# A change to a kernel

A Trainium2 kernel in raw Bass. Each change is traced through the code before it is run; then its result is given, and at the end why.

## The inputs

From the reference program:

~~~python
D_MODEL = 1024
BATCH = 1
SEQ = 256
DEPTH = 1
N_MOD = 6
EPS = 1e-6
GM_CHUNK = 128
GM_HEAD = 128
GM_GROUPS = D_MODEL // GM_HEAD
GM_WIDTH = GM_GROUPS * GM_HEAD
SSM_INNER = 2 * D_MODEL
SSM_HEAD_DIM = 64
SSM_HEADS = SSM_INNER // SSM_HEAD_DIM
SSM_GROUPS = 8
SSM_STATE = 128
SSM_CONV = 4
SSM_CHUNK = 128
CONV_DIM = SSM_INNER + 2 * SSM_GROUPS * SSM_STATE
D_FF = 4 * D_MODEL
IN_SIZES = (GM_WIDTH, GM_WIDTH, SSM_INNER, CONV_DIM, SSM_HEADS, D_MODEL, D_MODEL)
IN_WIDTH = sum(IN_SIZES)
DEPTH_2 = 2
N_MIXERS = 3
D_FF_2 = 2816
LN_EPS = 1e-5
DEEPNORM_ALPHA = (2 * DEPTH_2) ** 0.25
DEEPNORM_BETA = (8 * DEPTH_2) ** -0.25
A_HEADS = 8
A_HEAD_DIM = D_MODEL // A_HEADS
MOBA_BLOCK = 256
MOBA_TOPK = 3
MOBA_Q_CHUNK = 32
REL_BUCKETS = 32
REL_MAX_EXACT = REL_BUCKETS // 2
REL_MAX_DIST = 128
POOL_WINDOWS = (2, 4, 8, 16)
POOL_GROUP = D_MODEL // len(POOL_WINDOWS)
C_HEADS = 4
C_HEAD_DIM = D_MODEL // C_HEADS
C_CONV = 4
C_CHUNK = 64
_drawn_inputs = setup_inputs
def setup_inputs(seed=0):
    out = dict(first_inputs(seed))
    for name, value in second_inputs(seed + 1).items():
        if name != "x":
            out[name + "_2"] = value
    return out
def setup_inputs(seed=0):
    import zlib
    import numpy as np
    out = dict(_drawn_inputs(seed))
    spreads = {}
    factors = {'b_mod': 3.4,
     'gm_norm_w': 22.004,
     'gm_bs': 4.761,
     'conv_b': 8.0,
     'd_skip': 6.682,
     'ssm_norm_w': 6.571,
     'rel_bias_2': 4.799}
    for name, (base, spread) in spreads.items():
        noise = np.random.default_rng([zlib.crc32(name.encode()), seed]).standard_normal(out[name].shape)
        drawn = base * np.exp(spread * noise) if base else spread * noise
        out[name] = jnp.asarray(drawn.astype(out[name].dtype))
    for name, factor in factors.items():
        out[name] = (out[name] * factor).astype(out[name].dtype)
    return out
~~~

## The kernel

This version passes the check below. Parts that the changes do not touch are left out, as marked.

~~~python
import concourse.bass as bass
from concourse import mybir
from contextlib import ExitStack
F32 = mybir.dt.float32
F32R = mybir.dt.float32r
ACT = mybir.ActivationFunctionType
ALU = mybir.AluOpType
AX = mybir.AxisListType
P = 128
T = 256
TT = T // P
D = 1024
# ... lines 13 to 21 left out
HEADS = 8
HEAD_DIM = 128
SCALE = HEAD_DIM ** -0.5
SSM_HEADS = 32
HP = 64
COPY = 32
SSM_GROUPS = 8
# ... lines 29 to 33 left out
LEVEL = (0, 8, 14, 18)
BIAS_COLS = 2 * T
# ... lines 36 to 41 left out
MIDDLE = (
    [("v", 0, 1), ("v", 1, 1), ("u", 0, 1), ("u", 1, 0), ("u", 1, 1)]
    + two_panels("z", 0) + two_panels("xbc", 4) + two_panels("z", 1) + two_panels("xbc", 6) + two_panels("z", 2)
    + two_panels("xbc", 0) + two_panels("z", 3) + sum([two_panels("xbc", g) for g in (1, 2, 3, 5, 7)], [])
)
MOD_BEHIND = (2, 3, 4, 5, 6, 8, 9, 11, 13, 15, 17, 19, 20, 21, 23, 25)
def with_mod(panels):
    rows = []
    for n, panel in enumerate(panels):
        rows.append(panel)
        if n in MOD_BEHIND:
            k = MOD_BEHIND.index(n)
            rows.append(("mod", 4 + k // 2, k % 2))
    return rows
PLAN = (
    FRONT + with_mod(MIDDLE)
    + sum([two_panels(name, g) for name in ("gate_a", "gate_b", "branch_gm") for g in range(2)], [])
    + [("branch_ssm", g, p) for p in range(4) for g in range(2)]
# ... lines 60 to 62 left out
PLAN_BANKS = {
    ("v", 0): (0, 1), ("v", 1): (2, 4), ("u", 0): (5, 6), ("u", 1): (0, 1), ("z", 0): (2, 4), ("xbc", 4): (0, 1),
    ("z", 1): (2, 4), ("xbc", 6): (0, 1), ("z", 2): (2, 4), ("xbc", 0): (0, 1), ("z", 3): (2, 4),
    ("xbc", 1): (0, 1), ("xbc", 2): (2, 4), ("xbc", 3): (0, 1), ("xbc", 5): (2, 4), ("xbc", 7): (0, 1),
    ("gate_a", 0): (2, 0), ("gate_a", 1): (1, 2), ("gate_b", 0): (0, 1), ("gate_b", 1): (2, 0),
    ("branch_gm", 0): (1, 2), ("branch_gm", 1): (0, 1), ("branch_ssm", 0): (2, 4), ("branch_ssm", 1): (5, 6),
}
DENSE = [panel for panel in PLAN if panel[0] != "mod"]
MODS = len(PLAN) - len(DENSE)
STAGES = (
# ... lines 73 to 76 left out
    ("pool_in", 8, 2, "keep"), ("pool_group", 2, 2, "scale"), ("pool_out", 8, 2, "deep"),
    ("gu3", 8, 11, "glu"), ("down3", 22, 2, "deep"),
)
INDEX = {s[0]: n for n, s in enumerate(STAGES)}
# ... lines 81 to 86 left out
URGENT = ("add1", "deep", "keep", "scale")
# ... lines 88 to 96 left out
AT = {panel: n for n, panel in enumerate(DENSE)}
MOD_ORDER = [j for name, j, p in PLAN if name == "mod" and p == 0]
def previous_groups():
    holder, before_it = {}, {}
    for stage, g, p in DENSE:
        if p == 0:
            for h, bank in enumerate(PLAN_BANKS[stage, g]):
                before_it[stage, g, h] = holder.get(bank)
            for h, bank in enumerate(PLAN_BANKS[stage, g]):
# ... lines 106 to 111 left out
        GROUP_ORDER.setdefault(_stage, []).append(_g)
DENSE_ORDER = [(_stage, _g) for _stage, _g, _p in DENSE if _p == (3 if _stage == "branch_ssm" else 1)]
def taken_count(stage, g, h):
    return 2 * GROUP_ORDER[stage].index(g) + h + 1
# ... lines 116 to 121 stand in the diff
HEADS_TURNED = {2: (0,), 3: (1,), 4: (2,), 5: (3,), 6: (4,), 7: (5,), 8: (6,), 9: (7,)}
HEADS_SCORED = {0: (0, 1), 2: (2,), 3: (3,), 4: (4,), 5: (5,), 6: (6,), 7: (7,)}
HEADS_SUMMED = {4: (0,), 5: (1,), 6: (2,), 7: (3,), 9: (4,), 10: (5,), 11: (6, 7)}
# ... lines 125 to 130 left out
def two_blocks(nc, panels, x_in, c_in, cols_in, heads_in, ws_in, bs_in, wdt_in, rel_in, onehot_in, inv_in,
               skew, cum_rows, out):
    ctx = ExitStack()
    with ctx:
# ... lines 135 to 140 left out
        XS = sb("XS", [P, KD, 2, T])
# ... lines 142 to 166 left out
        v_nat = sb("v_nat", [P, KD, TT, P], F32, sgu)
# ... lines 168 to 187 left out
        xbc = sb("xbc", [P, 32, T], F32, phase)
        c_r = sb("c_r", [P, KD, COPY], F32, phase)
        cb = sb("cb", [P, 2, 3 * P], F32, phase)
        dtv = sb("dtv", [P, 5, TT, 32], F32, phase)
# ... lines 192 to 198 left out
        rows = sb("rows", [P, ROW_SLOTS, 6 * P], F32, phase)
# ... lines 200 to 212 left out
        v_tok = sb("v_tok", [P, TT, D], F32, attn)
# ... lines 214 to 228 left out
        banks = ctx.enter_context(nc.psum_tensor("banks", [P, 2 * BANKS, CHUNK], F32))
# ... lines 230 to 232 left out
        rows_landed = [sem(f"rows_landed_{r}") for r in range(ROW_SLOTS)]
# ... lines 234 to 241 left out
        S = {n: sem(n) for n in (
            "x_loaded params_loaded c_loaded late_loaded consts_ready c_silu c_zero "
            "v_folded x_folded rel_hi rel_split v_log mod_used mod_summed mod_rowed mod_turned mod_taken ws_loaded dt_got silu_done mix_sum "
# ... lines 245 to 251 stand in the diff
            "conv_first conv_tap tiny_set v_copied s_done s_biased s_max p_exp p_norm "
            "pt_done pt_copied o_done o_hi o_lo "
            "pool_hi pool_lo pool_f pads_clear pool_block pool_kept pool_y_hi pool_y_lo inv_loaded x_stored").split()}
        block = ctx.enter_context(nc.Block())
        xb = XS[:, :, 0, :]
        sq = XS[:, :, 1, :]
        causal = part[:, :, :].rearrange("p a t -> p (a t)")[:, 0:3 * P]
        ev8 = ev[:, :, :, :].rearrange("p a b t -> p (a b) t")
        def mod_bank(j):
            k = MOD_ORDER.index(j)
            return MOD_AT[k % 2 if k < 4 else 0]
        def decay(n):
            flat = ev[:, :, :, :].rearrange("p a b t -> p (a b t)")
            return flat[:, n % 2 * 6 * P:(n % 2 + 1) * 6 * P]
        def mod_rows(j):
            k = MOD_ORDER.index(j)
# ... lines 268 to 309 left out
        def bank_count(s, b):
            return (BANKS - 1) * NORMED.index(STAGES[s][0]) + b + 1
# ... lines 312 to 322 left out
        def raw_place(q):
            whole = PLAN.index(DENSE[q]) if q < len(DENSE) else q + MODS
# ... lines 325 to 363 left out
        def _(sp):
# ... lines 365 to 371 left out
            for q in range(RAW, len(PLAN) + RAW):
                name, g, p = PLAN[q - RAW]
                if name == "mod" and MOD_ORDER.index(g) < ROWS:
                    sp.wait_ge(S["mod_used"], 2 * MOD_ORDER.index(g) + p + 1)
                elif name == "mod":
                    sp.wait_ge(S["mod_summed"], 2 * (MOD_ORDER.index(g) - ROWS) + p + 1)
                else:
                    sp.wait_ge(panel_lo, 2 * (AT[name, g, p] + 1))
# ... lines 380 to 389 left out
            for g in range(4):
                sp.wait_ge(S["norm_x"], KD * 5 + 2 * (g + 1))
                two = slice(2 * g, 2 * g + 2)
                sp.dma_start(out[:, two, :], xb[:, two, :]).then_inc(S["x_stored"], 16)
            sp.wait_ge(S["x_stored"], 64)
        @block.gpsimd
        def _(pool):
# ... lines 397 to 411 left out
            pool.wait_ge(half_used, 2 * AT["u", 0, 0])
            pool.dma_start(ws[:, :, :], ws_in).then_inc(S["ws_loaded"], 16)
            pool.memset(bs[:, :], 0.0).then_inc(S["bs_clear"], 1)
            pool.wait_ge(S["bs_clear"], 1)
# ... lines 416 to 423 left out
            pool.tensor_copy(ones_r[:, :], ones[0:33, :]).then_inc(S["bs_rounded"], 1)
            pool.tensor_copy(bs_r[:, :], bs[:, :]).then_inc(S["bs_rounded"], 1)
            pool.wait_ge(S["bs_rounded"], 2)
            pool.tensor_tensor(bs_r[32:33, :], bs[32:33, :], bs_r[32:33, :], ALU.subtract).then_inc(S["bs_split"], 1)
            pool.wait_ge(S["bs_split"], 1)
            pool.wait_ge(S["squares"], 2 * KD)
            pool.tensor_tensor(sq[:, 0:4, :], sq[:, 0:4, :], sq[:, 4:8, :], ALU.add).then_inc(S["v_folded"], 1)
            pool.wait_ge(S["v_folded"], 1)
            pool.tensor_tensor(sq[:, 0:2, :], sq[:, 0:2, :], sq[:, 2:4, :], ALU.add).then_inc(S["v_folded"], 1)
            def gating(m):
                pool.wait_ge(S["y_skip"], m + 1)
                pool.tensor_tensor(xbc[:, m, :], xbc[:, m, :], z_t[:, m, :], ALU.mult).then_inc(S["y_gated"], 1)
            def y_lo(g):
                two = slice(2 * g, 2 * g + 2)
# ... lines 438 to 443 stand in the diff
            pool.wait_ge(S["cum_copied"], 1)
            pool.dma_start(cum_rows, cum_row[:, :]).then_inc(S["cum_stored"], 16)
            pool.wait_ge(S["cum_stored"], 16)
            for n in range(ROW_SLOTS):
# ... lines 448 to 451 left out
            diagonal = causal.rearrange("p (a i) -> p a i", i=P)[:, 0:3:2, :]
            pool.affine_select(out=diagonal, in_=diagonal, compare_op=ALU.is_ge, fill=0.0, base=0,
                               pattern=[[0, 2], [1, P]], channel_multiplier=-1).then_inc(S["causal_set"], 1)
# ... lines 455 to 472 stand in the diff
            skewed = skew.rearrange("q n -> (q n)")[P - 1:P - 1 + P * row].rearrange("(q n) -> q n", n=row)
            for h in range(HEADS):
                pool.dma_start(near[:, h, :], skewed[:, h * BIAS_COLS:h * BIAS_COLS + T]).then_inc(S["near_loaded"], 16)
            def add_first_group(n):
                k = n - 2
                done = BANKS * SUMMED_AHEAD.index(NORMED[k])
# ... lines 479 to 482 left out
                for b in range(1, 5):
# ... lines 484 to 487 left out
                    pool.tensor_tensor(total, XS[:, 0, :, :] if b == 1 else total, XS[:, b, :, :], ALU.add)\
# ... lines 489 to 492 left out
            for i in range(6):
# ... lines 494 to 501 left out
                for m in range(KD if i < 5 else 0):
                    at = COLS["ln_b"] + KD * i + m
                    pool.tensor_scalar(xb[:, m, :], xb[:, m, :], cols[:, at:at + 1], None, ALU.add)\
                        .then_inc(S["norm_x"], 1)
        @block.tensor
        def _(pe):
# ... lines 508 to 651 left out
            def stats(n, mean, stage=None):
                b = stat_bank(stage)
                if stage in NORMED:
# ... lines 655 to 677 left out
                    pe.matmul(square_at, mean_w[:, :], sq[:, KD - 1, :], start=False, stop=True).then_inc(S["stat_sums"], 1)
# ... lines 679 to 681 left out
                pe.matmul(banks[:, b, T:2 * T], mean_w[:, :], sq[:, 1, :], start=False, stop=True)                    .then_inc(S["stat_sums"], 1)
# ... lines 683 to 716 left out
            def dt_projection():
                pe.wait_ge(S["wdt_lo"], 1)
# ... lines 719 to 725 left out
                last.then_inc(S["dt_raw"], 1)
# ... lines 727 to 742 left out
            def v_mixed(j):
# ... lines 744 to 746 left out
                pe.wait_ge(S["bs_split"], 1)
# ... lines 748 to 755 left out
            def running_sums():
                a_v = dtv[:, 3, :, :]
                pe.wait_ge(S["dt_a"], 1)
# ... lines 759 to 764 left out
                pe.matmul(second, a_v[:, 0, :], ones[:, :].unsqueeze(1).to_broadcast([P, 2, P]), start=True, stop=False)
                pe.matmul(second, a_v[:, 1, :], tri[:, :].unsqueeze(1).to_broadcast([P, 2, P]),
                          start=False, stop=True).then_inc(S["cum_done"], 1)
            def normed_x(k):
                pe.wait_ge(S["norm_lo"], k + 1)
            plan_half(AT["v", 0, 0], 0, H, normed_x)
            mod_panel(3, 0)
            plan_half(AT["v", 0, 0], 1, H, normed_x)
            mod_panel(3, 1)
            for half in range(2):
                plan_half(AT["v", 1, 0], half, H)
            mod_columns(3)
            plan_half(AT["u", 0, 0], 0, H)
            mod_columns(1)
            plan_half(AT["u", 0, 0], 1, H)
            turned = 4
            for stage, g, p in PLAN[PLAN.index(("v", 0, 1)):PLAN.index(("gate_a", 0, 0))]:
                if stage == "mod":
                    continue
                q = AT[stage, g, p]
                plan_half(q, 0, H, normed_x if (stage, g) == ("v", 0) else None)
                if turned < 12 and PLAN.index(("mod", MOD_ORDER[turned], 1)) < PLAN.index((stage, g, p)):
# ... lines 787 to 798 left out
                if after == ("xbc", 4, 0):
                    v_turned(3)
                if after == ("xbc", 4, 1):
# ... lines 802 to 808 left out
            B = xbc[:, 16:24, :]
            C = xbc[:, 24:32, :]
            def scores_and_tokens(g):
                if g:
                    pe.wait_ge(S["cb_copied"], g)
# ... lines 814 to 818 left out
                for t in range(TT):
                    for m in range(2):
                        last = pe.transpose(banks[:, 4, (2 * t + m) * P:(2 * t + m + 1) * P],
                                            xbc[:, 2 * g + m, t * P:t * P + P], ident[:, :])
                last.then_inc(S["xt_done"], 1)
            def head_outputs(n):
                g = n // 2
                pe.wait_ge(S["m_done"], n + 1)
                pe.wait_ge(S["xdt_done"], 2 * (g + 1))
                if n >= 2:
                    pe.wait_ge(S["y_skip"], n - 1)
                m_of = decay(n)
                for r in range(2):
                    to = banks[HP * r:HP * r + HP, output_bank(n), 0:T]
                    cut = slice((n % 2 * 2 + r) * HP, (n % 2 * 2 + r + 1) * HP)
                    pe.matmul(to, xdt(g, 0)[:, cut], m_of[:, r * 3 * P:r * 3 * P + T], start=True, stop=False)
                    last = pe.matmul(to[:, P:T], xdt(g, 1)[:, cut], m_of[:, r * 3 * P + T:(r + 1) * 3 * P],
                                     start=False, stop=True)
                last.then_inc(S["y_done"], 1)
            def group_sums(g):
                pe.wait_ge(S["y_added"], g + 1)
                if g:
                    pe.wait_ge(S["y_var"], g)
                pe.matmul(banks[:, 3, 0:T], gmean_w[:, :], sq[:, 2 * (g % 2), :], start=True, stop=True)\
                    .then_inc(S["y_sums"], 1)
            pe.wait_ge(S["cum_copied"], 1)
            pe.wait_ge(S["cum_got"], 1)
            pe.wait_ge(S["mod_taken"], 12)
            pe.wait_ge(S["silu_done"], SSM_GROUPS - 1)
            for n in range(PAIRS):
                if n == 8:
                    pe.wait_ge(S["silu_done"], SSM_GROUPS)
                if n % 2 == 0:
                    scores_and_tokens(n // 2)
                for q, half in fill_halves(n):
                    plan_half(q, half, YA if DENSE[q][0] == "branch_gm" else H)
                if n % 2 == 0 and n >= 4:
# ... lines 856 to 872 stand in the diff
            stage_k8("ff1", H, norm_block(1), hi_block(1))
            stage_long("ff2", HH, 32, operand_of("ff1", 4))
            stats(3, False, "ff2")
# ... lines 876 to 886 left out
            def value_half(g, p, half):
# ... lines 888 to 891 left out
                for t in range(TT):
                    to, tokens = banks[:, value_bank(g, t), :], slice(t * P, t * P + P)
                    for c in (2 * half, 2 * half + 1):
                        k, w = 4 * p + c, slice(c * CHUNK, c * CHUNK + CHUNK)
# ... lines 896 to 990 left out
        def _(act):
# ... lines 992 to 998 left out
            def square(s, g, b):
# ... lines 1000 to 1003 left out
                act.activation(sq[:, BANKS * g + b, :], xb[:, BANKS * g + b, :], ACT.Square).then_inc(S["squares"], 1)
# ... lines 1005 to 1023 left out
            def relu2_post(s, g, G):
                need(act, operand_lo, before("operand", s) + g - 1)
                products_done(s, g)
                act.activation(ev[:, G, :, :], group_banks(G), ACT.Relu).then_inc(activated, 1)
# ... lines 1028 to 1046 left out
            def border_root(n, mean, stage_name):
                if mean:
                    act.wait_ge(S["mean_sum"], n - 3)
                    act.activation(st[:, 3, :], banks[:, stat_bank(stage_name), 0:T], ACT.Square).then_inc(S["stat_mean"], 1)
# ... lines 1051 to 1055 left out
                act.activation(st[:, 2, :], st[:, 1, :], ACT.Exp, scale=-0.5).then_inc(S["stat_root"], 1)
# ... lines 1057 to 1082 left out
            act.activation(wdt_r[:, :, 0, :], wdt[:, :, :], ACT.Copy).then_inc(S["wdt_hi"], 1)
            def split_half(q, half):
                split(q, *raw_place(q), halves=(half,))
            def x_rounded(blocks):
                for m in blocks:
                    act.wait_ge(S["norm_y"], m + 1)
                    act.activation(H[:, m, 0, :], ev8[:, m, :], ACT.Identity, bias=mod[:, m:m + 1])\
# ... lines 1090 to 1099 left out
            def bank_ready(stage, g, h):
                if h == 0:
                    act.wait_ge(first_bank_done, DENSE_ORDER.index((stage, g)) + 1)
                else:
                    act.wait_ge(half_used, 2 * AT[stage, g, 1] + 2)
            def evict(dest, func, stage, g, h, scale=1.0):
                bank_ready(stage, g, h)
                at = BANKS * g + 2 * h
                act.activation(dest[:, at:at + 2, :].rearrange("p b t -> p (b t)"), banks[:, PLAN_BANKS[stage, g][h], :],
                               func, scale=scale).then_inc(half_taken[stage], 1)
            def v_squares(g, h):
                act.wait_ge(half_taken["v"], taken_count("v", g, h))
                at = BANKS * g + 2 * h
                act.activation(sq[:, at:at + 2, :], v_t[:, at:at + 2, :], ACT.Square).then_inc(S["squares"], 2)
            def first_taps(g, h):
                n = GROUP_ORDER["xbc"].index(g)
                need(act, S["silu_done"], n - 1)
                bank_ready("xbc", g, h)
                for b in (2 * h, 2 * h + 1):
                    m = BANKS * g + b
                    w, c0 = COLS["conv_w"] + CONV * m + CONV - 1, COLS["conv_b"] + m
                    act.activation(ev[:, n % 2, b, :], banks[:, PLAN_BANKS["xbc", g][h], b % 2 * T:b % 2 * T + T],
                                   ACT.Identity, bias=cols[:, c0:c0 + 1], scale=cols[:, w:w + 1])\
                        .then_inc(S["conv_first"], 1)
            def conv_silu(n):
                g = GROUP_ORDER["xbc"][n]
                if g == 2:
                    act.wait_ge(S["mod_turned"], len(MOD_ORDER) - 1)
                act.wait_ge(half_taken["xbc"], 2 * n + 2)
                act.activation(by_group(xbc[:, :, :])[:, g, :, :], ev[:, n % 2, :, :], ACT.Silu).then_inc(S["silu_done"], 1)
# ... lines 1130 to 1136 left out
            def logs_and_roots():
                act.preload_act_table_set("natural_log_exp_and_others")
                act.activation(ea[:, :], heads[:, 1, :], ACT.Exp).then_inc(S["dt_ea"], 1)
                act.wait_ge(S["dt_y"], 1)
                act.activation(dtv[:, 0, :, :], dtv[:, 0, :, :], ACT.Exp).then_inc(S["dt_exp"], 1)
# ... lines 1142 to 1144 left out
                act.activation(st[:, 2, :], st[:, 1, :], ACT.Exp, scale=-0.5).then_inc(S["stat_root"], 1)
            def dt_log():
                act.wait_ge(S["dt_one"], 1)
                act.activation(dtv[:, 0, :, :], dtv[:, 0, :, :], ACT.Ln).then_inc(S["dt_ln"], 1)
            owed = None
            for q in range(AT["u", 0, 0], FILL):
# ... lines 1151 to 1153 left out
                if after == ("xbc", 4, 0):
                    for j in range(3):
                        copy_turned(j)
                if after == ("xbc", 4, 1):
                    copy_turned(3)
                if after == ("z", 2, 1):
                    act.wait_ge(S["cum_done"], 1)
                    act.activation(cum_row[:, :], banks[0:32, 6, 0:3 * P], ACT.Copy).then_inc(S["cum_copied"], 1)
                for half in range(2):
# ... lines 1163 to 1169 left out
                    if ends and name == "xbc":
# ... lines 1171 to 1177 left out
                if ends and name == "xbc":
                    owed = GROUP_ORDER["xbc"].index(g)
# ... lines 1180 to 1184 left out
                    sgu_rounded(0)
                    sgu_rounded(1)
                if after == ("z", 1, 1):
                    sgu_rounded(2)
# ... lines 1189 to 1200 stand in the diff
                    act.wait_ge(S["y_sums"], m // 2 - 1)
                act.activation(sq[:, m % 4, :], xbc[:, m, :], ACT.Square).then_inc(S["y_sq"], 1)
            def y_roots(first, count):
                act.wait_ge(S["y_var"], first + count)
                at = first % 4
                if first == 0:
                    act.preload_act_table_set("natural_log_exp_and_others")
                act.activation(st[:, at:at + count, :], st[:, at:at + count, :], ACT.Ln).then_inc(S["y_log"], count)
                act.wait_ge(S["y_log"], first + count)
                act.activation(st[:, at:at + count, :], st[:, at:at + count, :], ACT.Exp, scale=-0.5)\
                    .then_inc(S["y_root"], count)
            def y_hi(g):
# ... lines 1213 to 1218 stand in the diff
                    y_square(n - 2)
                for q, half in fill_halves(n):
                    split_half(q + SPLIT, half)
                    name, g, p = DENSE[q]
                    if p == 1 and half == 1 and name in ("gate_a", "gate_b"):
                        for h in range(2):
                            evict(gate_a if name == "gate_a" else gate_b, ACT.Tanh, name, g, h, 0.5)
                if n == 11:
                    y_roots(0, 4)
                if n >= 13:
                    y_hi(n - 13)
            y_hi(3)
            y_square(PAIRS - 2)
            y_square(PAIRS - 1)
            y_roots(4, 2)
            for q in range(AT["branch_ssm", 0, 0], len(DENSE)):
                name, g, p = DENSE[q]
                n = q - AT["branch_ssm", 0, 0]
                for half in range(2):
                    split_half(q + SPLIT, half)
                for half in range(2):
                    if p == 3:
                        view = MX[:, BANKS * g + 2 * half:BANKS * g + 2 * half + 2, 0, :]
# ... lines 1242 to 1251 stand in the diff
            stage("ff1", relu2_post)
            stage("ff2", squares_post)
            border_root(3, False, "ff2")
            norm_rounded(2, xb, None, "ff2")
            norms = [3]
            def layer_norm(stage_name, last=False):
# ... lines 1258 to 1261 left out
                else:
                    for m in range(KD):
                        act.wait_ge(S["norm_y"], KD * norms[0] + m + 1)
                        act.activation(xb[:, m, :], xb[:, m, :], ACT.Identity, bias=cols[:, at + m:at + m + 1])\
# ... lines 1266 to 1274 left out
            def exps(h):
                act.wait_ge(S["s_max"], h + 1)
                pr = probs[:, h % 4, :]
                act.activation(pr[:, 0:P], pr[:, 0:P], ACT.Exp, bias=sm[:, h, 2:3], accum_out=sm[:, h, 4:5])\
                    .then_inc(S["p_exp"], 1)
                act.activation(pr[:, P:3 * P], pr[:, P:3 * P], ACT.Exp, bias=sm[:, h, 3:4], accum_out=sm[:, h, 5:6])\
# ... lines 1281 to 1289 left out
            for i in range(14):
# ... lines 1291 to 1294 left out
                if i in (3, 7):
                    for t in range(TT):
# ... lines 1297 to 1302 left out
            for b in range(BANKS):
# ... lines 1304 to 1307 left out
                act.activation(sq[:, b, :], xb[:, b, :], ACT.Square).then_inc(S["squares"], 1)
# ... lines 1309 to 1328 left out
            def pool_rounded(n):
                b = (slice(BANKS, KD), slice(2, 4), slice(0, 2))[n]
                act.wait_ge(S["pool_f"], n + 1)
                act.activation(PG[:, b, 0, :], pooled[:, b, :], ACT.Copy).then_inc(S["pool_hi"], 1)
            def pool_scaled(n):
                act.wait_ge(half_used, 2 * POOLED + n + 1)
                for b in range(BANKS):
                    at = COLS["pool_scale"] + BANKS * (1 - n) + b
                    act.activation(H[:, BANKS * n + b, 0, :], banks[:, pool_bank(n, b), 0:T], ACT.Copy,
                                   scale=cols[:, at:at + 1]).then_inc(S["pool_y_hi"], 1)
# ... lines 1339 to 1358 left out
        def _(vec):
# ... lines 1360 to 1409 left out
            def relu2_post(s, g, G):
                vec.wait_ge(activated, before("activated", s) + g + 1)
                vec.tensor_tensor(ev[:, G, :, :], group_banks(G), ev[:, G, :, :], ALU.mult).then_inc(taken, 1)
# ... lines 1413 to 1430 left out
            def last_group(name, g, G, new_x):
                alone = name in SUMMED_AHEAD
                adds = {3: (5,)} if alone else {1: (1, 2), 2: (3,), 3: (4,), 4: (5,)} if name == "att_out" else {2: (4,), 3: (5,)}
                for b in range(BANKS + 1):
                    if b == BANKS - 1 and alone:
                        vec.wait_ge(S["norm_part"], BANKS * SUMMED_AHEAD.index(name) + BANKS)
# ... lines 1437 to 1466 left out
            def variance(n, mean, eps, stage=None):
# ... lines 1468 to 1475 left out
                elif stage in NORMED:
                    vec.tensor_scalar(st[:, 1, :], banks[:, b + 1, 0:T], eps, None, ALU.add).then_inc(S["stat_var"], 1)
                else:
                    vec.tensor_scalar(st[:, 1, :], banks[:, b, T:2 * T], eps, None, ALU.add).then_inc(S["stat_var"], 1)
# ... lines 1480 to 1482 left out
            def apply_norm(k, dest, scale, bias, stage_name, mean=False, operand=True):
                def scaled(m):
                    if mean:
                        vec.wait_ge(S["norm_centred"], KD * (k - 3) + m + 1)
                    vec.scalar_tensor_tensor(dest[:, m, :], xb[:, m, :], scale[:, m:m + 1], st[:, 2, :], ALU.mult,
                                             ALU.mult).then_inc(S["norm_y"], 1)
# ... lines 1489 to 1511 left out
            def mod_rowed(j):
                vec.wait_ge(S["mod_used"], 2 * MOD_ORDER.index(j) + 2)
                vec.tensor_copy(mod_rows(j), banks[:, mod_bank(j), :]).then_inc(S["mod_rowed"], 1)
            def mod_sums(j, p):
                q, k = PLAN.index(("mod", j, p)), MOD_ORDER.index(j)
# ... lines 1517 to 1520 left out
                for c in range(4):
                    weights, by = raw[:, q % RAW, c * CHUNK:c * CHUNK + CHUNK], c_r[:, 4 * p + c, 0:1]
                    if c == 0 and p == 0:
                        step(vec.tensor_scalar(to, weights, by, None, ALU.mult))
                    elif c < 3:
                        step(vec.scalar_tensor_tensor(to, weights, by, to, ALU.mult, ALU.add))
                    else:
                        vec.scalar_tensor_tensor(to, weights, by, to, ALU.mult, ALU.add).then_inc(S["mod_summed"], 1)
                vec.wait_ge(S["mod_summed"], 2 * (k - ROWS) + p + 1)
            def mod_column(j):
                at = 4 * j
                to, bias = mod[:, at:at + 4], cols[:, COLS["b_mod"] + at:COLS["b_mod"] + at + 4]
                vec.wait_ge(S["mod_turned"], MOD_ORDER.index(j) + 1)
                if j in (2, 3, 8, 9):
                    ins = vec.scalar_tensor_tensor(to, banks[:, mod_bank(j), 0:4], 1.0, bias, ALU.add, ALU.add)
                else:
                    ins = vec.tensor_tensor(to, banks[:, mod_bank(j), 0:4], bias, ALU.add)
                ins.then_inc(S["mod_taken"], 1)
            def x_scaled(m):
                vec.scalar_tensor_tensor(ev8[:, m, :], xb[:, m, :], mod[:, KD + m:KD + m + 1], st[:, 2, :], ALU.mult,
                                         ALU.mult).then_inc(S["norm_y"], 1)
            def x_rest(b):
                vec.wait_ge(S["norm_hi"], b + 1)
                vec.scalar_tensor_tensor(H[:, b, 1, :], ev8[:, b, :], mod[:, b:b + 1], H[:, b, 0, :], ALU.add,
# ... lines 1545 to 1562 left out
            step(vec.tensor_tensor(sq[:, 0:4, :], sq[:, 0:4, :], sq[:, 4:8, :], ALU.add))
            vec.tensor_tensor(sq[:, 0:2, :], sq[:, 0:2, :], sq[:, 2:4, :], ALU.add).then_inc(S["x_folded"], 1)
# ... lines 1565 to 1582 left out
            vec.wait_ge(S["wdt_hi"], 1)
            vec.tensor_tensor(wdt_r[:, :, 1, :], wdt[:, :, :], wdt_r[:, :, 0, :], ALU.subtract).then_inc(S["wdt_lo"], 1)
# ... lines 1585 to 1596 left out
            scratch, y_v, dt_v, a_v, ncum = (dtv[:, n, :, :] for n in range(5))
            def dt_argument():
                vec.wait_ge(S["dt_raw"], 1)
                raw_dt = banks[:, 7, 0:P].rearrange("p (t a h) -> p t a h", t=TT, a=2)
                step(vec.tensor_copy(scratch, raw_dt[:, :, 1, :]))
                step(vec.tensor_tensor(y_v, raw_dt[:, :, 0, :], scratch, ALU.add))
                step(vec.tensor_tensor(y_v, y_v, heads[:, 0, :].unsqueeze(1).to_broadcast([P, TT, 32]), ALU.add))
                vec.scalar_tensor_tensor(scratch, y_v, -1.0, y_v, ALU.mult, ALU.min).then_inc(S["dt_y"], 1)
                vec.wait_ge(S["dt_y"], 1)
                vec.engine_nop().then_inc(S["dt_got"], 1)
            def dt_plus_one():
                vec.wait_ge(S["dt_exp"], 1)
                vec.tensor_scalar(scratch, scratch, 1.0, None, ALU.add).then_inc(S["dt_one"], 1)
            def dt_and_a():
                vec.wait_ge(S["dt_ln"], 1)
                step(vec.scalar_tensor_tensor(dt_v, y_v, 0.0, scratch, ALU.max, ALU.add))
                vec.wait_ge(S["dt_ea"], 1)
                vec.scalar_tensor_tensor(a_v, dt_v, -1.0, ea[:, :].unsqueeze(1).to_broadcast([P, TT, 32]),
                                         ALU.mult, ALU.mult).then_inc(S["dt_a"], 1)
            def running_sums():
                vec.wait_ge(S["cum_done"], 1)
                vec.tensor_scalar(ncum, banks[:, 5, 0:64].rearrange("p (t h) -> p t h", t=TT), -1.0, None, ALU.mult)\
                    .then_inc(S["cum_got"], 1)
            def v_normed():
                vec.wait_ge(S["stat_root"], 2)
                for m in range(KD):
                    at = COLS["gm_norm"] + m
                    vec.scalar_tensor_tensor(v_t[:, m, :], v_t[:, m, :], cols[:, at:at + 1], st[:, 2, :], ALU.mult,
                                             ALU.mult).then_inc(S["sgu_vn"], 1)
            def sgu_gated(j):
                two = slice(2 * j, 2 * j + 2)
                vec.wait_ge(S["sgu_mix"], j + 1)
                mixed = banks[:, (6, 7, 5, 6)[j], :].rearrange("p (m t) -> p m t", m=2)
                vec.tensor_tensor(u_t[:, two, :], mixed, u_t[:, two, :], ALU.mult).then_inc(S["sgu_y"], 1)
            def sgu_rest(j):
                two = slice(2 * j, 2 * j + 2)
                vec.wait_ge(S["sgu_hi"], j + 1)
                vec.tensor_tensor(YA[:, two, 1, :], u_t[:, two, :], YA[:, two, 0, :], ALU.subtract).then_inc(S["sgu_lo"], 1)
            def other_taps(g, h):
                n = GROUP_ORDER["xbc"].index(g)
                bank = PLAN_BANKS["xbc", g][h]
                for tap in range(CONV - 2, -1, -1):
# ... lines 1639 to 1643 left out
                    for b in (2 * h, 2 * h + 1):
                        w = COLS["conv_w"] + CONV * (BANKS * g + b) + tap
                        last = vec.scalar_tensor_tensor(ev[:, n % 2, b, back:T], banks[:, bank, b % 2 * T:b % 2 * T + T - back],
                                                        cols[:, w:w + 1], ev[:, n % 2, b, back:T], ALU.mult, ALU.add)
                    last.then_inc(S["conv_tap"] if tap else half_taken["xbc"], 1)
            turned = 4
            for q in range(AT["u", 0, 0], FILL):
                name, g, p = DENSE[q]
                after = (name, g, p)
                place = PLAN.index(after)
# ... lines 1654 to 1661 left out
                for half in range(2):
                    split_half(q + SPLIT, half)
                    if name == "xbc" and p == 1:
                        other_taps(g, half)
                    if half == 0 and turned < 12 and PLAN.index(("mod", MOD_ORDER[turned], 1)) < place:
# ... lines 1667 to 1679 left out
                if after == ("xbc", 6, 0):
                    sgu_rest(2)
                    sgu_rest(3)
                if after == ("z", 2, 1):
                    running_sums()
# ... lines 1685 to 1698 stand in the diff
                    vec.wait_ge(S["m_done"], 2 * (g - 1))
                vec.tensor_tensor(cb[:, g % 2, :], banks[:, 6, 0:3 * P], causal, ALU.mult).then_inc(S["cb_copied"], 1)
            def tokens_times_dt(g):
# ... lines 1702 to 1704 left out
                for t in range(TT):
                    vec.tensor_tensor(xdt(g, t).rearrange("p (h d) -> p h d", h=4),
                                      banks[:, 4, t * T:t * T + T].rearrange("p (h d) -> p h d", h=4),
                                      dtv[:, 2, t, 4 * g:4 * g + 4].unsqueeze(2).to_broadcast([P, 4, HP]),
                                      ALU.mult).then_inc(S["xdt_done"], 1)
            def skip(m):
                at = COLS["d_skip"] + m
# ... lines 1712 to 1721 stand in the diff
                    vec.wait_ge(S["y_f"], 2 * (g - 3))
                vec.tensor_scalar(st[:, g % 4, :], banks[:, 3, 0:T], EPS, None, ALU.add).then_inc(S["y_var"], 1)
            def y_normed(g):
                vec.wait_ge(S["y_root"], g + 1)
                for m in (2 * g, 2 * g + 1):
                    at = COLS["ssm_norm"] + m
                    vec.scalar_tensor_tensor(xbc[:, m, :], xbc[:, m, :], cols[:, at:at + 1], st[:, g % 4, :],
                                             ALU.mult, ALU.mult).then_inc(S["y_f"], 1)
            def half_banks(stage, g, h):
                return banks[:, PLAN_BANKS[stage, g][h], :].rearrange("p (b t) -> p b t", t=T)
            def bank_ready(stage, g, h, panels):
                if h == 0:
                    vec.wait_ge(first_bank_done, DENSE_ORDER.index((stage, g)) + 1)
                else:
                    vec.wait_ge(half_used, 2 * AT[stage, g, panels - 1] + 2)
            def gate_times(g, h):
                two = slice(BANKS * g + 2 * h, BANKS * g + 2 * h + 2)
                vec.wait_ge(half_taken["gate_a"], taken_count("gate_a", g, h))
                bank_ready("branch_gm", g, h, 2)
                vec.scalar_tensor_tensor(gate_a[:, two, :], gate_a[:, two, :], 1.0, half_banks("branch_gm", g, h),
                                         ALU.add, ALU.mult).then_inc(half_taken["branch_gm"], 1)
            def mixed(g, h):
                two = slice(BANKS * g + 2 * h, BANKS * g + 2 * h + 2)
                vec.wait_ge(half_taken["gate_b"], taken_count("gate_b", g, h))
                bank_ready("branch_ssm", g, h, 4)
                vec.scalar_tensor_tensor(ev8[:, two, :], gate_b[:, two, :], 1.0, half_banks("branch_ssm", g, h),
                                         ALU.add, ALU.mult).then_inc(half_taken["branch_ssm"], 1)
                vec.wait_ge(half_taken["branch_ssm"], 2 * g + h + 1)
                vec.tensor_tensor(ev8[:, two, :], ev8[:, two, :], gate_a[:, two, :], ALU.add).then_inc(S["mix_sum"], 1)
            def mixed_rest(g, h):
                two = slice(BANKS * g + 2 * h, BANKS * g + 2 * h + 2)
                vec.wait_ge(operand_hi, 2 * g + h + 1)
                vec.scalar_tensor_tensor(MX[:, two, 1, :], ev8[:, two, :], 0.5, MX[:, two, 0, :], ALU.mult, ALU.subtract)\
# ... lines 1755 to 1761 stand in the diff
                if n % 2 == 0:
                    causal_scores(n // 2)
# ... lines 1764 to 1773 stand in the diff
                    if p == 1 and half == 1 and name == "branch_gm":
                        for h in range(2):
                            gate_times(g, h)
                if n >= 12:
# ... lines 1778 to 1798 stand in the diff
                        mixed_rest(g, half)
            stage_x("out", gated_x(16))
            variance(2, False, EPS, "out")
# ... lines 1802 to 1821 left out
            def biased_scores(h):
# ... lines 1823 to 1826 left out
                vec.scalar_tensor_tensor(pr[:, 0:P], b[:, 0:P], SCALE, near[:, h, P:T], ALU.mult, ALU.add)\
                    .then_inc(S["s_biased"], 1)
                vec.scalar_tensor_tensor(pr[:, P:3 * P], b[:, P:3 * P], SCALE, near[:, h, :], ALU.mult, ALU.add)\
# ... lines 1830 to 1834 left out
                vec.tensor_scalar(sm[:, h, 2:4], sm[:, h, 0:2], -1.0, None, ALU.mult).then_inc(S["s_max"], 1)
            def normed_probs(h):
# ... lines 1837 to 1839 left out
                vec.tensor_scalar(pr[:, 0:P], pr[:, 0:P], sm[:, h, 6:7], None, ALU.mult)
                vec.tensor_scalar(pr[:, P:3 * P], pr[:, P:3 * P], sm[:, h, 7:8], None, ALU.mult).then_inc(S["p_norm"], 1)
# ... lines 1842 to 1867 left out
            def doubled(w, first, last):
                reach = 2 ** w
                here = pw[:, LEVEL[w] + first - 2 * w:LEVEL[w] + last - 2 * w, :]
# ... lines 1871 to 1874 left out
                step(vec.tensor_tensor(here[:, :, PAD:], there[:, :, PAD:], there[:, :, PAD - reach:PAD + T - reach], ALU.add))
            def pool_means(*pairs):
                edge = max(WINDOWS)
                vec.wait_ge(S["inv_loaded"], 16)
                for w in pairs:
                    b, sums = slice(2 * w, 2 * w + 2), pw[:, LEVEL[w]:LEVEL[w] + 2, PAD:]
                    mark(vec.tensor_tensor(pooled[:, b, 0:edge], sums[:, :, 0:edge],
                                           inv[:, w, :].unsqueeze(1).to_broadcast([P, 2, edge]), ALU.mult))
                    step(vec.scalar_tensor_tensor(pooled[:, b, edge:T], sums[:, :, edge:T], 1.0 / WINDOWS[w],
                                                  pu[:, b, PAD + edge:], ALU.mult, ALU.subtract))
                b = slice(2 * pairs[0], 2 * pairs[-1] + 2)
                vec.tensor_tensor(pooled[:, b, 0:edge], pooled[:, b, 0:edge], pu[:, b, PAD:PAD + edge], ALU.subtract)\
                    .then_inc(S["pool_f"], 1)
            def pool_rest(n):
                b = (slice(BANKS, KD), slice(2, 4), slice(0, 2))[n]
# ... lines 1890 to 1928 left out
def kernel(**inputs):
# ... lines 1930 to 1940 left out
    u, v, z, xbc, dt, ga, gb = np.split(w_in, np.cumsum([D, D, 2 * D, 4 * D, SSM_HEADS, D])[:], axis=1)
# ... lines 1942 to 1991 left out
    args = [nc.dram_tensor(n, a.shape, F32, kind="ExternalInput").ap() for n, a in arrays.items()]
    args.append(nc.dram_tensor("bias_rows", (P, HEADS * BIAS_COLS), F32).ap())
    args.append(nc.dram_tensor("cum_rows", (SSM_HEADS, 3 * P), F32).ap())
    args.append(nc.dram_tensor("out_t", (P, KD, T), F32, kind="ExternalOutput").ap())
# ... lines 1996 to 1998 left out
~~~

## The check

Each version is built for the chip and then run in the instruction-level simulator with its race detector on. The run must end, and the outputs must be finite and agree with the reference within bounds. A version can fail by a data race, a semaphore race, a deadlock, NaN or inf, wrong values, a read of memory that it has not written, or a refusal by the build. The simulator fills memory that was never written with NaN and refuses most reads of bytes that still belong to an earlier tile.

## Change 1, to the kernel above

~~~diff
--- before.py
+++ after.py
@@ -116,6 +116,7 @@
 PAIRS = 2 * SSM_GROUPS
 FILL = AT["gate_a", 0, 0]
 ROW_SLOTS = 2
+HIDDEN_BEHIND = (0, 1, 3, 4)
 def fill_halves(n):
     first = 3 * (n // 2) + (2 if n % 2 else 0)
     return [(FILL + k // 2, k % 2) for k in range(first, first + (1 if n % 2 else 2))]
@@ -245,7 +246,7 @@
             "norm_whole stat_log mean_sum x_early squares stat_sums stat_var stat_root stat_mean norm_part norm_centred norm_y norm_hi norm_lo norm_x "
             "ident_r_ready "
             "sgu_vn sgu_vt sgu_vcopy sgu_mix sgu_y sgu_hi sgu_lo ws_masked "
-            "wdt_hi wdt_lo dt_raw dt_y dt_exp dt_one dt_ln dt_ea dt_a bs_clear bs_rounded bs_split y_log cum_done cum_got cum_copied cum_stored decay_args "
+            "wdt_hi wdt_lo dt_raw dt_y dt_exp dt_one dt_ln dt_ea dt_a bs_clear bs_rounded bs_split y_log cum_done cum_got cum_copied cum_stored "
             "cb_done cb_copied xt_done xdt_done exp_done causal_clear causal_set m_done y_done y_skip "
             "y_gated y_sq y_added y_sums y_var y_root y_f y_hi y_lo "
             "rel_loaded rel_masked rev_done rev_copied rev_other rev_stored near_loaded "
@@ -438,6 +439,10 @@
                 pool.wait_ge(S["y_hi"], g + 1)
                 pool.tensor_tensor(YB[:, two, 1, :], xbc[:, two, :], YB[:, two, 0, :], ALU.subtract)\
                     .then_inc(S["y_lo"], 1)
+            def squares_added(g):
+                at = 2 * (g % 2)
+                pool.wait_ge(S["y_sq"], 2 * (g + 1))
+                pool.tensor_tensor(sq[:, at, :], sq[:, at, :], sq[:, at + 1, :], ALU.add).then_inc(S["y_added"], 1)
             def rows_in(n):
                 pair = cum_rows[2 * n:2 * n + 2, :].rearrange("(o h) t -> o (h t)", o=1)
                 pool.dma_start(rows[:, n % ROW_SLOTS, :], pair.to_broadcast([P, 6 * P])).then_inc(rows_landed[n % ROW_SLOTS], 16)
@@ -455,18 +460,19 @@
             for n in range(PAIRS):
                 if n >= 2:
                     gating(n - 2)
-                pool.wait_ge(S["exp_done"], n + 1)
                 if n + ROW_SLOTS < PAIRS:
+                    pool.wait_ge(S["exp_done"], 4 * (n + 1))
                     rows_in(n + ROW_SLOTS)
-                pool.wait_ge(S["cb_copied"], n // 2 + 1)
-                two = decay(n).rearrange("p (r i) -> p r i", r=2)
-                pool.tensor_tensor(two, two, cb[:, n // 2 % 2, :].unsqueeze(1).to_broadcast([P, 2, 3 * P]),
-                                   ALU.mult).then_inc(S["m_done"], 1)
+                if n >= 4 and n % 2 == 0:
+                    squares_added((n - 4) // 2)
                 if n >= 13:
                     y_lo(n - 13)
             gating(PAIRS - 2)
+            squares_added(SSM_GROUPS - 2)
             gating(PAIRS - 1)
-            for g in range(3, SSM_GROUPS):
+            y_lo(3)
+            squares_added(SSM_GROUPS - 1)
+            for g in range(4, SSM_GROUPS):
                 y_lo(g)
             pool.wait_ge(half_used, 2 * FIRST_PANEL[INDEX["out"]])
             row = HEADS * BIAS_COLS - 1
@@ -856,17 +862,18 @@
                     group_sums((n - 4) // 2)
                 if n:
                     head_outputs(n - 1)
-            head_outputs(PAIRS - 1)
             for q in range(AT["branch_ssm", 0, 0], len(DENSE)):
                 p = DENSE[q][2]
+                n = q - AT["branch_ssm", 0, 0]
+                if n == 1:
+                    pe.wait_ge(S["y_skip"], PAIRS - 1)
                 for half in range(2):
                     pe.wait_ge(S["y_lo"], 2 * p + half + 1)
                     plan_half(q, half, YB)
-                n = q - AT["branch_ssm", 0, 0]
-                if n == 0:
-                    pe.wait_ge(S["y_skip"], PAIRS - 1)
-                if n < 2:
-                    group_sums(SSM_GROUPS - 2 + n)
+                    if n == 0 and half == 0:
+                        head_outputs(PAIRS - 1)
+                if 1 <= n < 3:
+                    group_sums(SSM_GROUPS - 3 + n)
             stage_k8("out", MX, lambda k: pe.wait_ge(operand_lo, -(-k // 2)))
             stats(2, False, "out")
             busy_border("out")
@@ -1189,12 +1196,17 @@
                     sgu_rounded(3)
             conv_silu(owed)
             def decays(n):
-                act.wait_ge(S["decay_args"], 4 * (n + 1))
+                act.wait_ge(rows_landed[n % ROW_SLOTS], 16 * (n // ROW_SLOTS) + 16)
                 if n < 2:
                     act.wait_ge(S["silu_done"], SSM_GROUPS - 1 + n)
                 if n >= 2:
                     act.wait_ge(S["y_done"], n - 1)
-                act.activation(decay(n), rows[:, n % ROW_SLOTS, :], ACT.Exp).then_inc(S["exp_done"], 1)
+                for r in range(2):
+                    h = 2 * n + r
+                    for t, (at, size) in enumerate(((0, T), (T, P))):
+                        here = slice(3 * P * r + at, 3 * P * r + at + size)
+                        act.activation(decay(n)[:, here], rows[:, n % ROW_SLOTS, here], ACT.Exp,
+                                       bias=dtv[:, 4, t, h:h + 1]).then_inc(S["exp_done"], 1)
             def y_square(m):
                 act.wait_ge(S["y_gated"], m + 1)
                 if m >= 4:
@@ -1213,6 +1225,7 @@
                 act.wait_ge(S["y_f"], 2 * (g + 1))
                 act.activation(YB[:, 2 * g:2 * g + 2, 0, :], xbc[:, 2 * g:2 * g + 2, :], ACT.Copy).then_inc(S["y_hi"], 1)
             act.wait_ge(S["sgu_lo"], 4)
+            act.wait_ge(S["cum_got"], 1)
             for n in range(PAIRS):
                 decays(n)
                 if n >= 2:
@@ -1242,10 +1255,10 @@
                         act.wait_ge(S["mix_sum"], 2 * g + half + 1)
                         act.activation(view, ev8[:, BANKS * g + 2 * half:BANKS * g + 2 * half + 2, :], ACT.Copy, scale=0.5)\
                             .then_inc(operand_hi, 1)
-                if n in (1, 2):
-                    y_roots(5 + n, 1)
-                if n < 4:
-                    y_hi(4 + n)
+                if n in (2, 3):
+                    y_roots(4 + n, 1)
+                if n in HIDDEN_BEHIND:
+                    y_hi(4 + HIDDEN_BEHIND.index(n))
             stage("out", squares_post)
             border_root(2, False, "out")
             norm_rounded(1, ev8, mod[:, 24:32], "out")
@@ -1685,14 +1698,12 @@
                 behind = PLAN[PLAN.index(DENSE[q + SPLIT]) + 1]
                 if behind[0] == "mod":
                     mod_sums(*behind[1:])
-            def decay_args(n):
-                vec.wait_ge(rows_landed[n % ROW_SLOTS], 16 * (n // ROW_SLOTS) + 16)
-                for r in range(2):
-                    h = 2 * n + r
-                    for t, (at, size) in enumerate(((0, T), (T, P))):
-                        args = rows[:, n % ROW_SLOTS, 3 * P * r + at:3 * P * r + at + size]
-                        vec.tensor_scalar(args, args, ncum[:, t, h:h + 1], 0.0, ALU.add, ALU.min)\
-                            .then_inc(S["decay_args"], 1)
+            def decayed_scores(n):
+                vec.wait_ge(S["exp_done"], 4 * (n + 1))
+                vec.wait_ge(S["cb_copied"], n // 2 + 1)
+                two = decay(n).rearrange("p (r i) -> p r i", r=2)
+                vec.scalar_tensor_tensor(two, two, 1.0, cb[:, n // 2 % 2, :].unsqueeze(1).to_broadcast([P, 2, 3 * P]),
+                                         ALU.min, ALU.mult).then_inc(S["m_done"], 1)
             def causal_scores(g):
                 vec.wait_ge(S["cb_done"], g + 1)
                 if g >= 2:
@@ -1712,10 +1723,6 @@
                 vec.wait_ge(S["y_done"], m + 1)
                 vec.scalar_tensor_tensor(xbc[:, m, :], xbc[:, m, :], cols[:, at:at + 1], banks[:, output_bank(m), 0:T],
                                          ALU.mult, ALU.add).then_inc(S["y_skip"], 1)
-            def squares_added(g):
-                at = 2 * (g % 2)
-                vec.wait_ge(S["y_sq"], 2 * (g + 1))
-                vec.tensor_tensor(sq[:, at, :], sq[:, at, :], sq[:, at + 1, :], ALU.add).then_inc(S["y_added"], 1)
             def y_variance(g):
                 vec.wait_ge(S["y_sums"], g + 1)
                 if g >= 4:
@@ -1755,7 +1762,6 @@
                     .then_inc(operand_lo, 1)
             vec.wait_ge(S["cum_got"], 1)
             vec.wait_ge(S["causal_set"], 1)
-            decay_args(0)
             for n in range(PAIRS):
                 if n >= 2:
                     skip(n - 2)
@@ -1764,10 +1770,7 @@
                     tokens_times_dt(n // 2)
                 if n >= 5 and n % 2:
                     y_variance((n - 5) // 2)
-                if n >= 4 and n % 2 == 0:
-                    squares_added((n - 4) // 2)
-                if n + 1 < PAIRS:
-                    decay_args(n + 1)
+                decayed_scores(n)
                 for q, half in fill_halves(n):
                     split_half(q + SPLIT, half)
                     name, g, p = DENSE[q]
@@ -1778,21 +1781,18 @@
                     y_normed(n - 12)
             skip(PAIRS - 2)
             skip(PAIRS - 1)
-            squares_added(SSM_GROUPS - 2)
             for q in range(AT["branch_ssm", 0, 0], len(DENSE)):
                 name, g, p = DENSE[q]
                 n = q - AT["branch_ssm", 0, 0]
-                if n in (1, 2):
-                    y_variance(5 + n)
-                if n == 1:
-                    squares_added(SSM_GROUPS - 1)
+                if n in (2, 3):
+                    y_variance(4 + n)
                 for half in range(2):
                     if p == 3:
                         mixed(g, half)
                     else:
                         split_half(q + SPLIT, half)
-                if n < 4:
-                    y_normed(4 + n)
+                if n in HIDDEN_BEHIND:
+                    y_normed(4 + HIDDEN_BEHIND.index(n))
                 if p == 3:
                     for half in range(2):
                         split_half(q + SPLIT, half)
~~~

### Trace

1. The hunks in order.
   - `HIDDEN_BEHIND = (0, 1, 3, 4)` is new. The semaphore `decay_args` is dropped.
   - GpSimd gains `squares_added` (`sq`, `y_sq`, `y_added`) and loses the `decay(n)` times `cb` product. Its tail is reordered, and the `exp_done` threshold becomes `4 * (n + 1)`.
   - TensorE issues `head_outputs(15)` after the first half of branch_ssm panel 0. Groups 6 and 7 are summed at n = 1, 2.
   - ScalarE reads `rows` directly, with bias `dtv[:, 4, t, h:h + 1]`, in four Exps. It gains a wait on `cum_got`, and `y_roots` and `y_hi` move.
   - VectorE loses `decay_args` and `squares_added`, gains `decayed_scores`, and moves `y_variance` and `y_normed`.

2. Are the Exp slices right? For r = 0 they are 0:256 and 256:384. For r = 1 they are 384:640 and 640:768. Together they cover all 768 columns that `decay(n)` spans. The removed code used the same (t, h) pairing with `ncum`, and `ncum` is `dtv[:, 4, :, :]`. The bias is a [128,1] SBUF operand. VectorE's `running_sums` writes it and increments `cum_got`, and ScalarE now waits on `cum_got`. The bytes are written before they are read.

3. `rows` slots. ScalarE waits for `16 * (n // 2) + 16`: 16 for n = 0, 1; 64 for n = 6; 128 for n = 15. GpSimd issues `rows_in(n + 2)` after `exp_done >= 4 * (n + 1)`, when all four Exps of pair n are complete. The last refill is n = 13, at 56. Each slot has its own semaphore and one DMA in flight, so a partial count cannot be filled by another transfer. VectorE no longer writes `rows`.

4. `decay(n)` buffers. `decays(n)` for n >= 2 waits for `y_done >= n - 1`, so TensorE has finished `head_outputs(n - 2)` in that slot. That matmul followed `m_done`, so VectorE's in-place product had ended too. Pairs 0 and 1 wait for `silu_done` 7 and 8. Slot 1 spans columns 768 to 1536, which cross both conv buffers, and the count of 8 covers both. VectorE reads after `exp_done` 4, 28 and 64 for n = 0, 6, 15. TensorE reads after `m_done` n + 1.

5. `cb`. `decayed_scores(n)` waits for `cb_copied >= n // 2 + 1`. `causal_scores(g)` overwrites `cb[g % 2]` after `m_done >= 2 * (g - 1)`: for g = 2 that is 2, so pairs 0 and 1 are done; for g = 7 it is 12, so pairs 10 and 11 are done. Both inputs of the product start at partition 0 of SBUF, in one quadrant, and the broadcast is only a zero step on a free dimension.

6. Does moving the clamp change the values? Before, it was exp(min(a, 0)); now it is min(exp(a), 1), which is equal in exact arithmetic. Under the diagonal mask a can be positive, by up to the sum of dt times exp(A_log) over 127 tokens. Should that exceed about 88, Exp gives +inf. The Trainium skill's ScalarE page gives +Inf to +Inf for exp and names no fault there. Then `ALU.min` with 1.0 gives 1, and `cb` was multiplied by `causal`, which is 0 at those places, so the product is 0 rather than inf times 0. No consumer meets an inf. Whether the Exp result itself overflows depends on dt bias and A_log draws that are left out, and whether an intermediate inf would be refused is left open. This stays a residual risk.

7. `squares_added` on GpSimd. All its operands are SBUF, which matters because GpSimd cannot reach PSUM. For g = 0 it runs at n = 4 and waits for `y_sq` 2, from `y_square(1)` at ScalarE's n = 3. For g = 5 at n = 14 it waits for 12, from `y_square(11)` at n = 13. The slots are 0, 1 or 2, 3, matching m % 4. `y_square(m)` reuses a slot after `y_sums >= m // 2 - 1`: for m = 4 that is 1, so group 0 was added and summed. TensorE waits for `y_added`. Increments still come from one engine.

8. Is there a cycle in the main loop? GpSimd at n = 4 waits for `y_skip` 3, then `exp_done` 20. `decays(4)` needs `y_done` 3, from `head_outputs(2)` at TensorE's n = 3. TensorE at n = 4 runs `group_sums(0)`, needing `y_added` 1, before `head_outputs(3)`; nothing feeding that needs `y_done` 4. VectorE's `y_variance(0)` at n = 5 precedes `decayed_scores(5)` and needs only TensorE's n = 4. The chain advances at every trip.

9. Tail of TensorE. Its n = 0, half 0 waits for `y_lo` 1, from GpSimd n = 13, from `y_hi(0)` at ScalarE n = 13, from `y_normed(0)` at VectorE n = 12. None of them needs `y_done` 16. Then `head_outputs(15)` needs `m_done` 16, from VectorE's n = 15, and `decays(15)` needs `y_done` 14. So it goes on.
   - Could the early half overwrite bank 4 while it is read? `head_outputs(14)`, issued before it, waited for `xdt_done >= 16`, which is `tokens_times_dt(7)` complete.
   - Banks 5 and 6 are written from n = 1, after `y_skip` 15.
   - `output_bank` is left out. The `y_skip` wait before n = 1 stands, as before, ahead of g = 1.

10. Tail of GpSimd. `gating(14)`, then `squares_added(6)` on `y_sq` 14, from `y_square(13)` in ScalarE's loop. `gating(15)` needs `y_skip` 16, after `head_outputs(15)`. `y_lo(3)` needs `y_hi(3)`, issued before `y_square(14)`. `squares_added(7)` needs `y_sq` 16; `y_square(14)` needs `y_gated` 15 and `y_sums` 6, both already due.

11. Tail order of sums. TensorE n = 1 sums group 6 (needs `y_var` 6, VectorE n = 15). VectorE n = 2 does `y_variance(6)`. TensorE n = 2 waits for `y_lo` 3, 4, then sums group 7 after `y_var` 7. VectorE n = 3 does `y_variance(7)`. ScalarE does `y_roots(6, 1)` at n = 2 and `y_roots(7, 1)` at n = 3. `y_normed` 4, 5, 6, 7 stand at n = 0, 1, 3, 4, and `y_hi` likewise. TensorE needs `y_lo` 5, 6 at n = 4 and 7, 8 at n = 6, each due earlier. `y_variance(7)` rewrites `st` slot 3 after `y_f` 8, from VectorE's n = 15.

12. Later reuse of shared memory. `mixed` writes `ev8` over the decay buffers from n = 6; VectorE passed `skip(15)`, on `y_done` 16, long before. ScalarE's new squares into `sq` come after its wait for `y_var` 8, hence after `y_sums` 8. Both reuses are ordered.

13. Weighing. Every moved wait has its producer ahead of it, and no buffer loses its order. The riskiest new access is ScalarE's read of `rows` and `dtv`, closed by `act.wait_ge(rows_landed[...])` and `act.wait_ge(S["cum_got"], 1)`. The unclamped Exp is the only open point, and the masked product absorbs it. The forecast is a pass, with an inf on the way as the likeliest way to be wrong.

Verdict before the run: it passes the check (chance of passing: 72 in 100).

### Result

The version produced NaN or inf.

~~~text
NonfiniteError: dt.float32@rows_set+768:[[1536, 128], [1, 256]]_acted has 31 nonfinite elements, 0.0946044921875%
~~~

## Trying a fix

Step 6's open overflow happened: offset 768 in a 1536-column pitch, 256 wide, is `rows` slot 1, r = 0, t = 0, whose unclamped Exp gave 31 nonfinite results. The argument must be bounded before Exp; filling only masked places on GpSimd keeps VectorE's fused product.

~~~diff
--- before.py
+++ after.py
@@ -247,5 +247,5 @@
             "ident_r_ready "
             "sgu_vn sgu_vt sgu_vcopy sgu_mix sgu_y sgu_hi sgu_lo ws_masked "
-            "wdt_hi wdt_lo dt_raw dt_y dt_exp dt_one dt_ln dt_ea dt_a bs_clear bs_rounded bs_split y_log cum_done cum_got cum_copied cum_stored "
+            "wdt_hi wdt_lo dt_raw dt_y dt_exp dt_one dt_ln dt_ea dt_a bs_clear bs_rounded bs_split y_log cum_done cum_got cum_copied cum_stored rows_cut "
             "cb_done cb_copied xt_done xdt_done exp_done causal_clear causal_set m_done y_done y_skip "
             "y_gated y_sq y_added y_sums y_var y_root y_f y_hi y_lo "
@@ -447,4 +447,11 @@
                 pair = cum_rows[2 * n:2 * n + 2, :].rearrange("(o h) t -> o (h t)", o=1)
                 pool.dma_start(rows[:, n % ROW_SLOTS, :], pair.to_broadcast([P, 6 * P])).then_inc(rows_landed[n % ROW_SLOTS], 16)
+            def cut_rows(n):
+                pool.wait_ge(rows_landed[n % ROW_SLOTS], 16 * (n // ROW_SLOTS) + 16)
+                for r in range(2):
+                    here = rows[:, n % ROW_SLOTS, 3 * P * r:3 * P * (r + 1)]
+                    here = here.rearrange("p (a i) -> p a i", i=P)[:, 0:3:2, :]
+                    pool.affine_select(out=here, in_=here, compare_op=ALU.is_ge, fill=-1e9, base=0,
+                                       pattern=[[0, 2], [1, P]], channel_multiplier=-1).then_inc(S["rows_cut"], 1)
             pool.wait_ge(S["cum_copied"], 1)
             pool.dma_start(cum_rows, cum_row[:, :]).then_inc(S["cum_stored"], 16)
@@ -458,4 +465,6 @@
             pool.affine_select(out=diagonal, in_=diagonal, compare_op=ALU.is_ge, fill=0.0, base=0,
                                pattern=[[0, 2], [1, P]], channel_multiplier=-1).then_inc(S["causal_set"], 1)
+            for n in range(ROW_SLOTS):
+                cut_rows(n)
             for n in range(PAIRS):
                 if n >= 2:
@@ -468,4 +477,6 @@
                 if n >= 13:
                     y_lo(n - 13)
+                if n + ROW_SLOTS < PAIRS:
+                    cut_rows(n + ROW_SLOTS)
             gating(PAIRS - 2)
             squares_added(SSM_GROUPS - 2)
@@ -1197,5 +1208,5 @@
             conv_silu(owed)
             def decays(n):
-                act.wait_ge(rows_landed[n % ROW_SLOTS], 16 * (n // ROW_SLOTS) + 16)
+                act.wait_ge(S["rows_cut"], 2 * (n + 1))
                 if n < 2:
                     act.wait_ge(S["silu_done"], SSM_GROUPS - 1 + n)
~~~

Only the diagonal blocks can hold positive arguments; their masked places become about -1e9, whose Exp is 0, and kept places stay exact. `rows_cut` reaches 2 * (n + 1) before Exp n, and a slot's refill still follows its four Exps. GpSimd's cut of pair n + 2 needs nothing from ScalarE beyond trip n. The new risks are the added GpSimd accesses and a fault that the inf hid, such as an ordering slip in the reordered tail. Chance of passing: 82 in 100.

The patched version passed the check.

The run confirms that filling the masked places before Exp removes the nonfinite results; the patched version was not run on a chip. The patch cures the fault and keeps `decayed_scores` fused on VectorE. It adds 32 GpSimd selects, and it gives up an overlap: `cut_rows(n + ROW_SLOTS)` makes GpSimd wait for the refill issued in the same trip before its next `gating`. No run tested that placement apart from the select.

## Why change 1 failed

The check states the rule that decides this: a version fails by NaN or inf, and the message applies it to an instruction's own result. Before the change, `ALU.add, ALU.min` with 0.0 capped the argument ahead of Exp.

On a chip harm is unlikely (not run): min makes +inf 1, and `cb` is zero there through `causal`. This rests on the code's arithmetic.

The trace in hindsight. Step 6 found the mechanism, left open whether an intermediate inf would be refused, and still argued it away: "No consumer meets an inf." That sentence is false as written: `decayed_scores` reads the inf out of `decay(n)`, and only its product is finite. The check's own words do not exempt an intermediate. Step 13 repeated the error with "the masked product absorbs it".

The printed code gave the warning: moving the clamp behind Exp removes the only bound on an argument that covers a block of 128 tokens against 128 tokens, with i before j in almost half of the places. The draws behind dt and A are left out, so the size was uncertain. Step 13 did name an inf on the way as the likeliest way to be wrong, yet it still forecast a pass.

Step 6's equality of values holds in exact arithmetic, and the recounted thresholds of steps 3, 4 and 8 hold. The patched version keeps the late `ALU.min`, which now has only rounding above 1 at kept places to cap.

To carry over. When a change moves a clamp from before an Exp to after it, bound the Exp argument over every element, masked ones included; a later min or zero mask does not keep the intermediate finite for a checker that looks at each result.
